# A change to a kernel

A Trainium2 kernel in raw Bass. Each change is traced through the code before it is run; then its result is given, and at the end why.

## The inputs

From the reference program:

~~~python
D_MODEL = 2048
BATCH = 1
SEQ = 256
DEPTH = 1
N_META = 16
CONV_W = D_MODEL // 2
N_CONV_GROUPS = 16
CONV_K = 3
RWKV_W = D_MODEL // 2
HEAD_N = 64
N_RWKV_HEADS = RWKV_W // HEAD_N
DECAY_LORA = 96
AAA_LORA = 96
GATE_LORA = 256
D_FF = 5632
FFN_K = 3
RMS_EPS = 1e-6
GN_EPS = 64e-5
DECAY_SCALE = math.exp(-0.5)
CONV_COLS = 3 * CONV_W
RWKV_COLS = 3 * RWKV_W + DECAY_LORA + AAA_LORA + GATE_LORA
IN_COLS = CONV_COLS + RWKV_COLS
N_MIXERS = 4
HEAD_DIM = 64
N_HEADS = D_MODEL // HEAD_DIM
N_KV_HEADS = N_HEADS // 4
GQA_GROUP = N_HEADS // N_KV_HEADS
WINDOW = 128
Q_BLOCK = 128
DIFF_HEADS = D_MODEL // (2 * HEAD_DIM)
DIFF_V_DIM = 2 * HEAD_DIM
HGRN_HEAD_DIM = 128
HGRN_HEADS = D_MODEL // HGRN_HEAD_DIM
HGRN_CHUNK = 64
IDX_HEADS = 16
IDX_DIM = 64
TOPK_MAX = 256
CONV_WIDTH = 3
NUM_BUCKETS = 32
MAX_DISTANCE = 128
N_SWA = len(range(0, DEPTH, N_MIXERS))
N_DIFF = len(range(1, DEPTH, N_MIXERS))
N_HGRN = len(range(2, DEPTH, N_MIXERS))
SWA_IN = sum(SWA_SPLITS)
def setup_inputs(seed=0):
    out = dict(first_inputs(seed))
    for name, value in second_inputs(seed + 1).items():
        if name != "x":
            out[name + "_2"] = value
    return out
def setup_inputs(seed=0):
    import zlib
    import numpy as np
    out = dict(_drawn_inputs(seed))
    spreads = {}
    factors = {'w_decay_up': 8.0, 'k_k': 7.489, 'ln_x_b': 3.223, 'swa_sinks_2': 5.346}
    for name, (base, spread) in spreads.items():
        noise = np.random.default_rng([zlib.crc32(name.encode()), seed]).standard_normal(out[name].shape)
        drawn = base * np.exp(spread * noise) if base else spread * noise
        out[name] = __import__('jax').numpy.asarray(drawn.astype(out[name].dtype))
    for name, factor in factors.items():
        out[name] = (out[name] * factor).astype(out[name].dtype)
    return out
~~~

## The kernel

This version passes the check below. Parts that the changes do not touch are left out, as marked.

~~~python
import math
from contextlib import ExitStack
import numpy as np
import concourse.bass as bass
from concourse import mybir
F32 = mybir.dt.float32
F32R = mybir.dt.float32r
ALU = mybir.AluOpType
ACT = mybir.ActivationFunctionType
P = 128
D = 2048
KT = D // P
# ... lines 13 to 52 left out
SLOTS_OF = [["gram", "turn"] + [part + str(l) for l in range(1, LEVELS[c]) for part in "PJ"] + ["update", "output"]
# ... lines 54 to 59 left out
HALVES = {"gram": 2, "turn": 2, "P1": 1, "J1": 2, "P2": 1, "J2": 2, "P3": 1, "J3": 2, "P4": 1, "J4": 2, "P5": 1,
          "J5": 2, "update": 2, "output": 1}
THIRD_HALVES = {**HALVES, "update": 1, "output": 2}
LAST_HALVES = {"gram": 2, "turn": 2, "P1": 2, "J1": 2, "J3": 2, "update": 2, "output": 1, "center": 1, "var": 2}
FIRST_HALVES = {**HALVES, "gram": 3, "turn": 1}
# ... lines 65 to 76 left out
N_PAIRS = 16
SHORT_PAIRS = 13
# ... lines 79 to 102 left out
def program(nc, d):
    with ExitStack() as ctx:
# ... lines 105 to 227 left out
        ps = ctx.enter_context(nc.psum_tensor("ps", [P, 8, 512], F32))
# ... lines 229 to 279 left out
        p_turned, pt_ready, o_done, o_high, o_low = (sem("p_turned"), sem("pt_ready"), sem("o_done"),
                                                     sem("o_high"), sem("o_low"))
# ... lines 282 to 389 left out
        def _(pool):
# ... lines 391 to 397 left out
            for s, (name, n) in enumerate(SUMS):
# ... lines 399 to 411 left out
                if name == "in2":
# ... lines 413 to 415 left out
                    for i in range(N_PAIRS):
# ... lines 417 to 439 left out
        def _(act):
# ... lines 441 to 651 left out
            for c in range(N_RC):
# ... lines 653 to 659 left out
                refill(SLOT[c, "turn"])
# ... lines 661 to 694 left out
            refill(SLOT[LAST, "var"])
            act.wait_ge(yg_ready, 2)
            act.activation(yrh[:, :, TA - TG:LG], yg[:, :, TA - TG:LG], ACT.Copy).then_inc(y_high, 1)
            act.dma_start(h[:], d["ht"]).then_inc(h_again, 16)
            plain("w_out", lambda g: mix_group("w_out", g, mix, LG), ahead=4, late=4)
            take_root("w_out")
            def residual_tile(name, k, t0, gain, base):
                act.wait_ge(h_ready, base + k + 1)
                x_tile(name, k, t0, gain)
            def feed_forward(name, block2):
                first = FIRST[name]
                P0 = PAIRS if block2 else 0
                def gated(p):
                    if not (isinstance(p, int) and p + P0 == 0):
                        act.wait_ge(av_ready, p + P0)
                    act.wait_ge(cv_ready, p + P0 + 1)
                    act.activation(sg[:], cv[:], ACT.Silu).then_inc(sg_ready, 1)
                def activated(p):
                    act.wait_ge(av_ready, p + P0 + 1)
                    act.activation(acth[:, bass.ds(p * 4, 4), :], av[:], ACT.Copy).then_inc(act_high, 1)
                def low_halves(p, half):
                    act.wait_ge(chunk_used, p * 16 + (first + 8 + 8 * half))
                    act.wait_ge(group_read, p * 2 + (G0[name] + half - 1))
                    act.wait_ge(rstd_ready, SUM[name] + 1)
                    act.activation(ups[half][:], ps[:, 4 * half:4 * half + 4, SEQ:2 * SEQ], ACT.Copy).then_inc(ups_ready, 1)
                def pair(p):
                    if block2:
                        highs(p * 16 + (first + 12), 1)
                        low_halves(p, 0)
                        highs(p * 16 + (first + 13), 2, 1)
                        gated(p)
                        highs(p * 16 + (first + 15), 6, 3)
                        low_halves(p, 1)
                        highs(p * 16 + (first + 21), 3, 1)
                    else:
                        highs(p * 16 + (first + 12), 3)
                        gated(p)
                        highs(p * 16 + (first + 15), 6, 3)
                        low_halves(p, 1)
                        highs(p * 16 + (first + 21), 3, 1)
                    activated(p)
                    highs(p * 16 + (first + 24), 4)
                highs(first + 19, 1, 3)
                gated(0)
                highs(first + 20, 4)
                activated(0)
                highs(first + 24, 4)
                with act.Fori(1, PAIRS) as p:
                    pair(p)
            opening("gate_up", lambda k: residual_tile("gate_up", k, TG, "g_pre_ffn", 0))
            feed_forward("gate_up", False)
            plain("down", lambda g: mix_group("down", g, mixf, SEQ), ahead=8)
            take_root("down")
            opening("in2", lambda k: residual_tile("in2", k, TU, "norm0", 16))
            act.dma_start(sinks[:], d["sinks"]).then_inc(sinks_landed, 16)
            act.wait_ge(bias_stored, 16)
            act.wait_ge(x_high, 48)
            bias_src = bass.AP(scratch.tensor, 0, [[1, P], [384, N_HEADS], [1, SEQ]])
            act.dma_start(bias[:], bias_src).then_inc(bias_landed, 16)
            highs(FIRST["in2"] + 19, 3, 3)
            act.wait_ge(chunk_used, FIRST["in2"] + 16)
            act.wait_ge(group_read, G0["in2"] + 1)
            act.wait_ge(rows_ready, 1)
            act.activation(vt[:, 0], ps[:, 4, :], ACT.Copy, scale=rstd_rows[:, 0:1])
            act.activation(vt[:, 1], ps[:, 5, :], ACT.Copy, scale=rstd_rows[:, 1:2]).then_inc(group_read, 1)
            highs(FIRST["in2"] + 22, 3, 2)
            highs(FIRST["in2"] + 25, 3, 1)
            def softmax_pair(i):
                s = i % 2
                act.wait_ge(sc_ready, i + 1)
                act.wait_ge(sink_ready, i + 1)
                if i >= 2:
                    act.wait_ge(p_turned, i - 1)
                    act.wait_ge(sum_ready, i - 1)
                for e in range(2):
                    for b, cols in enumerate((slice(0, QB + 1), slice(QB + 1, SINKW))):
                        last = act.activation(pr[:, s, e, cols], sc[:, s, e, cols], ACT.Exp, scale=-1.0,
                                              bias=negmax[:, s, e, b:b + 1], accum_out=rowsum[:, s, e, b:b + 1])
                    if e == 0 and i >= SHORT_PAIRS:
                        turn_out(i - 1)
# ... lines 775 to 782 stand in the diff
                act.wait_ge(o_done, i + 1)
                act.activation(y2h[:, i], ps[:, 7, SEQ:2 * SEQ], ACT.Copy).then_inc(o_high, 1)
            for i in range(N_PAIRS + 2):
                if i >= 2:
                    out_high(i - 2)
# ... lines 788 to 796 stand in the diff
            for n in WEAVE_USED[-1][1]:
                high(n + RING, n % RING)
            plain("out2", lambda g: mix_group("out2", g, mix2, SEQ), ahead=WOVEN_OUT)
            take_root("out2")
            opening("up2", lambda k: residual_tile("up2", k, TU, "norm2", 32))
            feed_forward("up2", True)
            act.wait_ge(chunk_used, FIRST["down2"])
            act.dma_start(gain[:], bass.AP(d["gain"].tensor, 0, [[0, P], [1, D]])).then_inc(gain_landed, 16)
            def rows_of_h(t):
                act.wait_ge(h_turned, t + 1)
                act.activation(ht[:, t], ps[:, 4:8, :].rearrange("p b n -> p (b n)"), ACT.Copy).then_inc(ht_ready, 1)
            def square_rows(g, t):
                if g + t:
                    act.wait_ge(squared, 2 * g + t)
                act.activation(spent[:], ps[:, 2 * g + t, :], ACT.Square, accum_out=squares[:, t, g:g + 1]).then_inc(squared, 1)
            def squares_of_rows(g):
                if g < 3:
                    act.wait_ge(chunk_used, FIRST["down2"] + (g + 1) * CHUNKS["down2"])
                    square_rows(g, 0)
                    square_rows(g, 1)
                    if g == 2:
                        act.activation(warmed[:, 5:6], eps[:], ACT.Sqrt)
                    return
                act.wait_ge(partial_ready, 1)
                for t in range(2):
                    if t == 0:
                        act.wait_ge(half_done, 1)
                    else:
                        act.wait_ge(chunk_used, N_CHUNKS)
                    square_rows(g, t)
                    act.wait_ge(squared, 7 + t)
                    act.activation(spread[:, t:t + 1], squares[:, t, 3:4], ACT.Sqrt, scale=1.0 / D,
                                   bias=partial[:, t:t + 1]).then_inc(spread_root, 1)
            rows_of_h(0)
            highs(FIRST["down2"] + 12, 1)
            rows_of_h(1)
            plain("down2", squares_of_rows, ahead=9)
        @block.vector
        def _(dve):
            steps = Count()
            def half_split(kk):
                dve.tensor_tensor(wl[:, 0, kk], raw[:, 0, kk], wh[:, 0, kk].bitcast(F32), ALU.subtract).then_inc((half_low, low_ready)[kk], 1)
            def low(n, slot):
                dve.wait_ge(high_ready, n + 1)
                dve.tensor_tensor(wl[:, slot], raw[:, slot], wh[:, slot].bitcast(F32), ALU.subtract).then_inc(low_ready, 1)
            def lows(first, count, slot=0):
                for c in range(count):
                    low(first + c, (slot + c) % RING)
            def clamp(first, count):
                return max(0, min(count, N_CHUNKS - first))
            def more(first, count):
                slot = first % RING
                with dve.Fori(0, count // RING) as i:
                    lows(i * RING + first, RING, slot)
                lows(first + count // RING * RING, count % RING, slot)
            def inverse_root(name, dst):
                s, n = SUM[name], TOKENS[name]
                dve.wait_ge(root_ready, s + 1)
                dve.reciprocal(dst[:, 0:n], root[:, 0:n]).then_inc(rstd_ready, 1)
                dve.wait_ge(rstd_ready, s + 1)
            def inverse_column_of(name):
                dve.wait_ge(root_ready, SUM[name] + 1)
                b, _, m = token_parts(name)[-1]
                dve.reciprocal(inverse_column[0:m, 0:b + 1], root_column[0:m, 0:b + 1]).then_inc(column_ready, 1)
                dve.wait_ge(row_done, OUTPUTS.index(name) + 1)
            def x_low_tile(name, k, t0, gain):
                n = TOKENS[name]
                dve.wait_ge(x_high, 16 * XSPLIT[name] + k + 1)
                high, low = x_halves(name)
                dve.scalar_tensor_tensor(low[:, k, 0:n], h[:, k, t0:t0 + n], vcol(gain, k), high[:, k, 0:n].bitcast(F32),
                                         ALU.mult, ALU.subtract).then_inc(x_low, 1)
            def opening(name, pair):
                first = FIRST[name]
                for c in range(8):
                    pair(c)
                    if first:
                        if c == 2:
                            lows(first + 5, 1, 1)
                        elif c > 2:
                            lows(first + 2 * c, 2, 2 * c % RING)
# ... lines 877 to 1153 left out
            for c in range(N_RC):
# ... lines 1155 to 1173 left out
                s = SLOT[c, "turn"]
# ... lines 1175 to 1426 left out
            def scores(i):
                s = i % 2
                dve.wait_ge(s_ready, i + 1)
                if i >= 2:
                    dve.wait_ge(p_ready, i - 1)
                for e in range(2):
                    rev = bias[:, head(i, e), ::-1]
                    sink = nsinks[:, head(i, e):head(i, e) + 1]
                    dve.tensor_tensor_reduce(sc[:, s, e, 0:QB], ps[:, 4 + e, 0:QB], rev[:, QB:SEQ], -1.0, sink, ALU.add,
                                             ALU.min, negmax[:, s, e, 0:1])
                    last = dve.tensor_tensor_reduce(sc[:, s, e, QB + 1:SINKW - 1], ps[:, 4 + e, QB:384], rev, -1.0, sink,
                                                    ALU.add, ALU.min, negmax[:, s, e, 1:2])
                last.then_inc(sc_ready, 1)
# ... lines 1440 to 1450 left out
            def out_low(i):
                dve.wait_ge(o_high, i + 1)
                dve.tensor_tensor(y2l[:, i], ps[:, 7, SEQ:2 * SEQ], y2h[:, i].bitcast(F32), ALU.subtract).then_inc(o_low, 1)
            for i in range(N_PAIRS + 2):
                if i % 4 == 0 and i < N_PAIRS:
# ... lines 1456 to 1458 left out
                if i < N_PAIRS:
# ... lines 1460 to 1464 left out
                    scores(i)
# ... lines 1466 to 1470 left out
                if i < N_PAIRS:
# ... lines 1472 to 1512 left out
        def _(pe):
# ... lines 1514 to 1755 left out
            for c in range(N_RC):
# ... lines 1757 to 1807 left out
                finish(c, "turn")
# ... lines 1809 to 1991 left out
                def x_up(k):
                    return high[:, k, n - SEQ:n], low[:, k, n - SEQ:n]
                def x_both(k):
                    return x2[:, k], None
                open_two(name, (x_gate, x_up), (n, SEQ))
                def x_up_both(k):
                    return xx[:, :, k, TU:L], None
                first, second = (x_both, x_both) if name == "up2" else (x_gate, x_up_both)
                with pe.Fori(1, PAIRS) as p:
                    pe.wait_ge(group_read, 2 * p + (r0 - 1))
                    group(name, 2 * p, 0, first, n)
                    pe.wait_ge(group_read, 2 * p + r0)
                    group(name, 2 * p + 1, 1, second, SEQ)
            def down(name, p0):
                whole(name, lambda k: (act2[:, k], None), lambda k: (act2[:, k, 0], act2[:, k, 1]), SEQ,
                      lambda k: pe.wait_ge(act_low, p0 + k // 4 + 1))
            feed_forward("gate_up")
            down("down", 0)
            def values_by_rows(n, c):
                pe.wait_ge(low_ready, n + 1)
                for kk in range(2):
                    k = 2 * c + kk
                    for t in range(2):
                        tokens, out = slice(QB * t, QB * (t + 1)), ps[:, 4 + t, :]
                        pe.matmul(out, xh[:, k, tokens], wh[:, n % RING, kk, :], start=(k == 0), stop=False)
                        pe.matmul(out, xh[:, k, tokens], wl[:, n % RING, kk, :], start=False, stop=False)
                        last = pe.matmul(out, xl[:, k, tokens], wh[:, n % RING, kk, :], start=False, stop=(k == KT - 1))
                last.then_inc(chunk_used, 1)
                if c == 6:
                    pe.wait_ge(rstd_ready, SUM["in2"] + 1)
                    for t in range(2):
                        last = pe.matmul(ps[:, 6, t:t + 1], rstd[:, QB * t:QB * (t + 1)], ident[:, 0:1], start=True, stop=True)
                    last.then_inc(rows_turned, 1)
            open_two("in2", (x_of(SEQ), x_of(SEQ)), (SEQ, SEQ), values_by_rows)
            def in2_piece(g, c0, c1):
                n0 = FIRST["in2"] + 8 * g + c0
                chunks_of("in2", n0, n0 % RING, 0, x_of(SEQ), SEQ, range(c0, c1))
            pe.wait_ge(group_read, G0["in2"] + 1)
            in2_piece(2, 0, 8)
            pe.wait_ge(group_read, G0["in2"] + 2)
            def fill_attention(part):
                for x in part:
                    n, kk = WEAVE_FIRST + x // 2, x % 2
                    if kk == 0:
                        pe.wait_ge(low_ready, n + 1)
                    if x < 48:
                        g, k = 3 + x // 16, x % 16
                        if k == 0:
                            pe.wait_ge(group_read, G0["in2"] + g)
                        hi, lo = xh[:, k, 0:SEQ], xl[:, k, 0:SEQ]
                    else:
                        k = x - 48
                        if k == 0:
                            pe.wait_ge(group_read, G0["out2"])
                        pe.wait_ge(o_low, k + 1)
                    for m in range(4):
                        w_high, w_low = wh[:, n % RING, kk, m * P:(m + 1) * P], wl[:, n % RING, kk, m * P:(m + 1) * P]
                        if x >= 48:
                            pe.matmul(ps[:, m, :], w_high, yy[:, k].rearrange("p s n -> p (s n)"), start=(k == 0), stop=False)
                            last = pe.matmul(ps[:, m, 0:SEQ], w_low, yy[:, k, 0], start=False, stop=(k == KT - 1))
                            continue
                        pe.matmul(ps[:, m, 0:SEQ], w_high, hi, start=(k == 0), stop=False)
                        pe.matmul(ps[:, m, 0:SEQ], w_high, lo, start=False, stop=False)
                        last = pe.matmul(ps[:, m, 0:SEQ], w_low, hi, start=False, stop=(k == KT - 1))
                    if kk:
                        last.then_inc(chunk_used, 1)
            def scores(i):
                g2 = i // 4
                if i % 4 == 0:
                    pe.wait_ge(q_first, g2 + 1)
                if i % 4 == 1:
                    pe.wait_ge(group_read, G0["in2"] + 3 + g2)
                if i:
                    pe.wait_ge(sc_ready, i)
                for b, (q0, cols) in enumerate(((0, slice(0, QB)), (QB, slice(QB, 384)))):
                    for e in range(2):
                        rows = HEAD_ROWS[e]
                        last = pe.matmul(ps[:, 4 + e, cols], qf[rows, i, q0:q0 + QB], kf[rows, g2, 0:QB + q0], start=True, stop=True)
                last.then_inc(s_ready, 1)
            def turn(i):
# ... lines 2072 to 2078 stand in the diff
                        last = pe.transpose(ps[:, 6 + x // 4, QB * (x % 4):QB * (x % 4 + 1)], pr[:, i % 2, e, col:col + QB], ident[:])
                last.then_inc(p_turned, 1)
            def values(i):
                g2 = i // 4
                pe.wait_ge(pt_ready, i + 1)
                for b, terms in enumerate((((0, 0),), ((0, 1), (1, 2)))):
                    for x, (kb, t) in enumerate(terms):
                        for e in range(2):
                            last = pe.matmul(ps[HEAD_ROWS[e], 7, SEQ + QB * b:SEQ + QB * (b + 1)],
                                             vt[:, kb, P * g2 + 64 * e:P * g2 + 64 * e + 64], pt[:, i % 2, 3 * e + t, :],
                                             start=(x == 0), stop=(x == len(terms) - 1))
                last.then_inc(o_done, 1)
# ... lines 2091 to 2103 stand in the diff
            chunks_of("out2", n0, n0 % RING, 0, lambda k: (yy[:, k], None), SEQ, range(WOVEN_OUT, 8),
                      lambda k: pe.wait_ge(o_low, k + 1))
            pe.wait_ge(o_low, N_PAIRS)
            group("out2", 1, 1, lambda k: (yy[:, k], None), SEQ)
            pe.wait_ge(group_read, G0["out2"] + 1)
            group("out2", 2, 0, lambda k: (yy[:, k], None), SEQ)
            last_group("out2", lambda k: (yy[:, k, 0], yy[:, k, 1]), SEQ)
            square_sum("out2")
            feed_forward("up2")
            def turn_h(t):
                pe.wait_ge(group_read, G0["down2"])
                pe.wait_ge(h_ready, 48)
                if t:
                    pe.wait_ge(ht_ready, t)
                for k in range(KT):
                    last = pe.transpose(ps[:, 4 + k // 4, P * (k % 4):P * (k % 4 + 1)],
                                        h[:, k, TU + P * t:TU + P * (t + 1)], ident[:])
                last.then_inc(h_turned, 1)
            per = CHUNKS["down2"]
            for g in range(4):
                if g < 2:
                    pe.wait_ge(group_read, G0["down2"] - 1)
                if g == 2:
                    pe.wait_ge(ht_ready, 2)
                order = [(c, kk, t) for c in range(per) for kk in range(2) for t in range(2)]
                if g == 3:
                    tail = [(c, kk, t) for t in range(2) for c in range(per - 4, per) for kk in range(2)]
                    order = order[:-16] + tail
                for c, kk, t in order:
                    n = FIRST["down2"] + g * per + c
                    slot = n % RING
                    k = 2 * c + kk
                    if g == 0 and c in (9, 11) and kk == t == 0:
                        turn_h((c - 9) // 2)
                    if t == 0:
                        pe.wait_ge(low_ready, n + 1)
                    if g == 0 and t == 0:
                        pe.wait_ge(act_low, PAIRS + k // 4 + 1)
                    tokens = slice(P * t, P * (t + 1))
                    out = ps[:, 2 * g + t, :]
                    pe.matmul(out, acth[:, k, tokens], wh[:, slot, kk, :], start=(k == 0), stop=False)
                    pe.matmul(out, acth[:, k, tokens], wl[:, slot, kk, :], start=False, stop=False)
                    last = pe.matmul(out, actl[:, k, tokens], wh[:, slot, kk, :], start=False, stop=(k == 2 * per - 1))
                    if kk and t:
                        last.then_inc(chunk_used, 1)
                    elif (g, c, kk) == (3, per - 1, 1):
                        last.then_inc(half_done, 1)
def _features(v):
    return np.asarray(v).reshape(-1, P).T
def _chunks(w):
    rows, cols = w.shape
    w = w.reshape(rows // 256, 2, P, cols // 512, 512)
    return np.ascontiguousarray(w.transpose(3, 0, 2, 1, 4)).reshape(-1, P, 2, 512)
def _pad(w, axis, n):
    widths = [(0, 0)] * w.ndim
    widths[axis] = (0, n)
    return np.pad(w, widths)
def _lora_parts(v, axis):
    a, b, c = np.split(v, [LORA, 2 * LORA], axis=axis)
    return [_pad(a, axis, P - LORA), _pad(b, axis, P - LORA), c]
def _constants():
    i = np.arange(P)
    same_head = (i[:, None] // C == i[None, :] // C).astype(np.float32)
    src, dst = i[:, None] % C, i[None, :] % C
    lsrc, ldst = i[:, None] % C, np.arange(C)[None, :]
    lmask = np.stack([(lsrc // (2 * m) == ldst // (2 * m)) * (lsrc % (2 * m) < m) * (ldst % (2 * m) >= m)
                      for m in (1, 2, 4, 8, 16, 32)], axis=1)
    t = np.arange(C)[None, :]
    gmask = np.stack([(i[:, None] % C) < t, (i[:, None] % C) <= t], axis=1)
    identc = lsrc == ldst
    center = np.eye(P) - same_head / HEAD
    reset = np.ones((P, L))
    reset[:, 0:L:C] = 0.0
    dist = np.arange(384) - (QB - 1)
    ok = (dist >= 0) & (dist < QB)
    near = np.maximum(dist, 0)
    far = np.log(np.maximum(near, 1).astype(np.float32) / np.float32(16)) / np.float32(math.log(8.0))
    bucket = np.where(near < 16, near, np.minimum(16 + (far * 16).astype(np.int32), 31))
    onehot = (np.arange(32)[:, None] == bucket[None, :]) & ok[None, :]
    maskrow = np.broadcast_to(np.where(ok, 0.0, MASKED), (32, 384))
# ... lines 2184 to 2232 left out
~~~

## The check

Each version is built for the chip and then run in the instruction-level simulator with its race detector on. The run must end, and the outputs must be finite and agree with the reference within bounds. A version can fail by a data race, a semaphore race, a deadlock, NaN or inf, wrong values, a read of memory that it has not written, or a refusal by the build. The simulator fills memory that was never written with NaN and refuses most reads of bytes that still belong to an earlier tile.

## Change 1, to the kernel above

~~~diff
--- before.py
+++ after.py
@@ -775,8 +775,8 @@
                 last.then_inc(p_ready, 1)
             def turn_out(i):
                 act.wait_ge(p_turned, i + 1)
-                if i >= 2:
-                    act.wait_ge(o_done, i - 1)
+                if i:
+                    act.wait_ge(o_low, i)
                 act.activation(pt[:, i % 2].rearrange("p t q -> p (t q)"),
                                ps[:, 6:8, :].rearrange("p b n -> p (b n)")[:, 0:6 * QB], ACT.Copy).then_inc(pt_ready, 1)
             def out_high(i):
@@ -788,9 +788,11 @@
                 if i:
                     for n in WEAVE_USED[i - 1][1]:
                         high(n + RING, n % RING)
+                if 1 <= i < SHORT_PAIRS:
+                    turn_out(i - 1)
                 if i < N_PAIRS:
                     softmax_pair(i)
-                if 1 <= i < SHORT_PAIRS or i == N_PAIRS:
+                if i == N_PAIRS:
                     turn_out(i - 1)
                 for n in WEAVE_USED[i][0]:
                     high(n + RING, n % RING)
@@ -2072,7 +2074,9 @@
                 pe.wait_ge(pn_ready, i + 1)
                 if i:
                     pe.wait_ge(pt_ready, i)
-                    pe.wait_ge(o_low, i)
+                    early = i + 1 < SHORT_PAIRS
+                    if i > early:
+                        pe.wait_ge(o_low, i - early)
                 for e in range(2):
                     for t, col in enumerate((0, QB + 1, 2 * QB + 1)):
                         x = 3 * e + t
@@ -2091,13 +2095,16 @@
             for i in range(N_PAIRS + 2):
                 if i == N_PAIRS + 1:
                     fill_attention(WEAVE_FILL[i][0])
+                if 1 <= i < SHORT_PAIRS:
+                    turn(i - 1)
+                    scores(i)
                 if i >= 2:
                     values(i - 2)
-                if i < N_PAIRS:
+                if i == 0 or SHORT_PAIRS <= i < N_PAIRS:
                     scores(i)
                 if i <= N_PAIRS:
                     fill_attention(WEAVE_FILL[i][0])
-                if 1 <= i <= N_PAIRS:
+                if SHORT_PAIRS <= i <= N_PAIRS:
                     turn(i - 1)
                 fill_attention(WEAVE_FILL[i][1])
             n0 = FIRST["out2"] + WOVEN_OUT
~~~

### Trace

1. Hunks in order.
 - ACT `turn_out(i)`: `if i >= 2: wait_ge(o_done, i - 1)` becomes `if i: wait_ge(o_low, i)`. It reads banks 6 and 7 (768 columns, so bank 7 columns 0:256) and writes `pt[:, i % 2]`.
 - ACT loop: for i = 1..12 `turn_out(i-1)` moves before `softmax_pair(i)`. i = 16 stays after. i = 13..15 stay inside `softmax_pair`.
 - PE `turn(i)`: the `o_low` threshold becomes `i - early`, with `early` true for i ≤ 11.
 - PE loop: for i = 1..12 the order is `turn(i-1)`, `scores(i)`, `values(i-2)`. For 13..15 it stays `values`, `scores`, fill, `turn`. i = 16 keeps its `turn`.

2. Call counts. PE turns are 0..11 at trips 1..12 and 12..15 at trips 13..16, so each is made once. Scores are 0 at trip 0, 1..12 at trips 1..12, and 13..15 at trips 13..15, so 16 in all. ACT turn_out gives 0..11 early, 12..14 inside softmax for i = 13..15, and 15 at trip 16. All 16 indices match `p_turned` and `pt_ready`.

3. Can `turn` overwrite bank 7 while the previous output is still being read? `values(j)` writes bank 7 columns 256:512. ACT reads them in `out_high` and DVE in `out_low`. The Trainium skill says two engines in one bank and quadrant collide even on disjoint columns.
 - Trip 2: `turn(1)` has `i > early` as 1 > 1, false, so no o_low wait. No `values` has run yet, so nothing is reading an output there. `pt_ready >= 1` covers `turn_out(0)`.
 - Trip 3: `turn(2)` waits `o_low >= 1`. The last issued values is 0, and it has been evacuated.
 - Trip 7: `turn(6)` waits `o_low >= 5`. The last issued is values(4).
 - Trip 12: `turn(11)` waits `o_low >= 10`. The last issued is values(9).
 - Trip 13: values(11) is issued first, then `turn(12)` with `early` false waits `o_low >= 12`. Trip 16: values(14), then `turn(15)` waits 15.
 The threshold equals the number of values already issued every time.

4. Can `values(i-2)` write bank 7 while ACT reads `turn(i-1)`'s columns? At trip 2, `turn(1)` completes and `p_turned` is 2, so ACT's old condition in `turn_out(1)` would let it start beside out_low(0). The new line `act.wait_ge(o_low, i)` asks for `o_low >= 1`, which needs out_low(0), hence values(0) finished and both its readers done. At trip 12, `turn_out(11)` waits 11, and values(10) is the one issued there. Nothing later writes: values(i-1) needs `pt_ready >= i`, the increment of that same turn_out. The pair is ordered both ways.

5. Is `values(i-2)` ordered after the readers of values(i-3)? In trips 3..12 the preceding turn waited `o_low >= i-2`, which is exactly that. Trip 13 has no such turn first: values(11) waits only `pt_ready >= 12`. That comes from `turn_out(11)`, which had waited `o_low >= 11`, so out_low(10) is finished. Trip 14 has turn(12)'s `o_low >= 12` before values(12). The seam holds.

6. Does interleaving harm data or bits? `values` has `start=True` in bank 7 after `turn(i-1)` filled columns 0:256. The Trainium skill says the first matmul clears bits, not data, so the transposed probabilities remain readable. No `turn` falls between a start and its accumulating term, as each function runs whole. Banks 4 and 5 keep the `sc_ready >= i` guard in PE scores.

7. Buffers. `pt[:, i % 2]` was last read by values(i-2). `o_low >= i` implies values(i-1) finished, which is stronger than the removed `o_done >= i-1`. For i = 1 the slot is fresh. `pr[:, s]` is guarded in `softmax_pair(i)` by `p_turned >= i-1`. ACT's new order leaves `turn_out(i-1)` ahead of softmax(i), so the slots only drain earlier.

8. Is there a cycle PE–ACT at trip i ≤ 12? PE `turn(i-1)` needs `pn_ready >= i`, `pt_ready >= i-1` and `o_low >= i-2`. The second is turn_out(i-2), at ACT trip i-1, ahead of softmax(i-1). The third belongs to values(i-3), one PE trip back. PE `values(i-2)` also needs only `pt_ready >= i-1`. ACT then does out_high(i-2), the highs for `WEAVE_USED[i-1][1]` (chunks used in PE trip i-1), turn_out(i-1) after out_low(i-2), and softmax(i). No PE instruction of trip i up to `values` waits on softmax(i).

9. Does DVE close a cycle? turn_out(i-1) now stands before softmax(i) and needs out_low(i-2). If DVE waited for `p_ready >= i+1` before out_low(i-2), it would hang. The old trips 13..15 had turn_out(i-1) inside softmax(i), needing turn(i-1), which needed `o_low >= i-1`. So in those trips of the passing kernel out_low(i-2) already precedes any such wait; the loop is one body, though its lines 1466 to 1470 are left out.

10. The other cycle: `turn(i-1)` now precedes `scores(i)` on PE. If the normalisation of pair i-1 depended on a DVE step placed after DVE `scores(i)`, which waits `s_ready >= i+1`, then PE would wait on `pn_ready` for ever at trip 1. The lines with `sum_ready` and `pn_ready` are left out. What is printed is a final block under `if i < N_PAIRS:` after `scores(i)`, and a Pool loop `for i in range(N_PAIRS)`. Both guards fit work on pair i within trip i. A lagged block would need a guard from 1 to N_PAIRS. This stays open but leans safe.

11. Weave. The order of fill calls is unchanged, so `chunk_used` counts are unchanged. `fill_attention` with x ≥ 48 waits `o_low >= k+1`, and fills still follow `values(i-2)` in each trip. The `q_first` and `group_read` waits in scores depend on fills of earlier trips, which still precede them. `o_low` is incremented only in `out_low`, so no other increment meets the new wait.

12. Weighing: every bank 7 pair is ordered, and the trip 12 to 13 seam holds through `pt_ready`. The riskiest new access is ACT's read of bank 7 beside `out_low(i-2)`, closed by `act.wait_ge(o_low, i)`. The remaining danger is a deadlock from unseen lines of the DVE or Pool order. The forecast is a pass.

Verdict before the run: it passes the check (chance of passing: 80 in 100).

### Result

The version passed the check. It also gave the right result on a Trainium2 chip.

## Why change 1 passed

A near version failed with a data race:

~~~text
PsumBankConflict: PSUM bank conflict (core 0): DVE READ(ps) and the earlier Activation READ(ps) both use PSUM bank 7, partitions 0-31, and nothing orders them: the earlier instruction is Activation instruction #768 and engine DVE is only synchronized with Activation instructions through #767.
Prior Instruction I-2208 : ACT Activation wait:S[o_done]>=1 out=[dt.float32@pt_set+768:[[1536, 128], [1, 768]]] in=[dt.float32@ps_set+3072:[[4096, 128], [1, 768]], 0, 1, 0] func=ActivationFunctionType.Copy  update:S[pt_ready]++1
[cut]
~~~

From that version to this one:

~~~diff
--- before.py
+++ after.py
@@ -777,5 +777,5 @@
                 act.wait_ge(p_turned, i + 1)
                 if i:
-                    act.wait_ge(o_done, i)
+                    act.wait_ge(o_low, i)
                 act.activation(pt[:, i % 2].rearrange("p t q -> p (t q)"),
                                ps[:, 6:8, :].rearrange("p b n -> p (b n)")[:, 0:6 * QB], ACT.Copy).then_inc(pt_ready, 1)
@@ -786,9 +786,9 @@
                 if i >= 2:
                     out_high(i - 2)
-                if 1 <= i < SHORT_PAIRS:
-                    turn_out(i - 1)
                 if i:
                     for n in WEAVE_USED[i - 1][1]:
                         high(n + RING, n % RING)
+                if 1 <= i < SHORT_PAIRS:
+                    turn_out(i - 1)
                 if i < N_PAIRS:
                     softmax_pair(i)
~~~

The tightest place is PSUM bank 7. `turn_out` reads its columns 0:256 while `out_high` and `out_low` read columns 256:512. With the moved calls, PE issues `turn(i-1)` before `values(i-2)`, so a finished turn no longer shows that the later output has been evacuated. `act.wait_ge(o_low, i)` supplies that order. For `turn_out(1)` it requires `o_low >= 1`, hence `values(0)`, `out_high(0)` and `out_low(0)` are finished.

The near version had `act.wait_ge(o_done, i)`. Its message names an Activation with `wait:S[o_done]>=1`, writing `pt_set+768` and reading 768 columns from `ps_set+3072`: that is `turn_out(1)`. `o_done` shows only that `values(0)` ended. The DVE read is likely `out_low(0)`, which waits for `o_high` alone and could run beside it. The other hunk only places `turn_out` after the weave highs and adds no order against DVE.

The deciding rule, from both the message and the PSUM skill page, is that two engines' reads of one bank and quadrant must be ordered, even on disjoint columns.

On PE, `pe.wait_ge(o_low, i - early)` covers every value already issued. At the seam, `values(11)` needs `pt_ready >= 12`, behind `turn_out(11)` with `o_low >= 11`.

The trace in hindsight. The forecast was right. Step 4 decided it: it demanded that both readers of `values(i-2)` finish before ACT reads bank 7, and step 3 had already stated that disjoint columns still collide. The recounted thresholds hold: `turn(6)` waits 5, `turn(11)` waits 10, `turn(12)` waits 12 and `turn(15)` waits 15. One clause of step 11 is false: fills do not follow `values(i-2)` in every trip, since at i = 17 `fill_attention(WEAVE_FILL[i][0])` stands before `values(15)`. The change left that order as it was, so the verdict is not touched.

Steps 9 and 10 rested on left-out DVE and Pool lines, step 10 partly on a guess about loop guards. Steps 8 and 11 leaned on the unprinted weave tables. The completed run settles these deadlock doubts for this version.

To carry over. When a PSUM-evacuating read is moved ahead of other work, check that its wait covers every other engine's read of the same bank and quadrant, not only the end of the matmul that wrote there.
